# A change to a kernel

A Trainium2 kernel in raw Bass. Each change is traced through the code before it is run; then its result is given, and at the end why.

## The inputs

From the reference program:

~~~python
D_MODEL = 1024
BATCH = 1
SEQ = 256
DEPTH = 2
HEAD_DIM = 64
A_HEADS = 8
A_KV = 2
B_HEADS = 8
B_KV = 2
C_HEADS = 16
D_FF = 2816
GRID_W = 64
Q_BLOCK = 128
WINDOW = 128
NA_KH = 8
NA_KW = 16
ROPE_THETA = 10000.0
EPS = 1e-6
EVEN_IN = (A_HEADS + 2 * A_KV + B_HEADS + 2 * B_KV) * HEAD_DIM
EVEN_OUT = (A_HEADS + B_HEADS) * HEAD_DIM
ODD_IN = 3 * C_HEADS * HEAD_DIM
ODD_OUT = C_HEADS * HEAD_DIM
NEG_INF = -1e30
DEPTH_2 = 1
N_ATTN_HEADS = 8
ATTN_HEAD_DIM = 64
ATTN_WIDTH = N_ATTN_HEADS * ATTN_HEAD_DIM
N_REC_HEADS = 4
REC_HEAD_DIM = 128
REC_WIDTH = N_REC_HEADS * REC_HEAD_DIM
D_MIX = ATTN_WIDTH + REC_WIDTH
IN_COLS = 3 * ATTN_WIDTH + N_ATTN_HEADS + 4 * REC_WIDTH
CONV_WIDTH = 3
FOX_BLOCK = 128
HGRN_CHUNK = 64
LN_EPS = 1e-5
RMS_EPS = 1e-6
DEEPNORM_ALPHA = (2.0 * DEPTH_2) ** 0.25
DEEPNORM_BETA = (8.0 * DEPTH_2) ** -0.25
_drawn_inputs = setup_inputs
def setup_inputs(seed=0):
    out = dict(first_inputs(seed))
    for name, value in second_inputs(seed + 1).items():
        if name != "x":
            out[name + "_2"] = value
    return out
def setup_inputs(seed=0):
    import zlib
    import numpy as np
    out = dict(_drawn_inputs(seed))
    spreads = {}
    factors = {'a_q_norm': 6.509,
     'a_k_norm': 7.196,
     'b_sink': 8.0,
     'c_rel_bias': 3.087,
     'fox_f_bias_2': 4.666,
     'fox_norm_g_2': 3.433,
     'hgrn_norm_g_2': 6.089,
     'ln_mix_b_2': 2.846,
     'conv_b_2': 8.0,
     'ln_ffn_b_2': 2.737}
    for name, (base, spread) in spreads.items():
        noise = np.random.default_rng([zlib.crc32(name.encode()), seed]).standard_normal(out[name].shape)
        drawn = base * np.exp(spread * noise) if base else spread * noise
        out[name] = __import__('jax').numpy.asarray(drawn.astype(out[name].dtype))
    for name, factor in factors.items():
        out[name] = (out[name] * factor).astype(out[name].dtype)
    return out
~~~

## The kernel

This version passes the check below. Parts that the changes do not touch are left out, as marked.

~~~python
from contextlib import ExitStack
import numpy as np
import concourse.bass as bass
from concourse import mybir
F32 = mybir.dt.float32
F32R = mybir.dt.float32r
I32 = mybir.dt.int32
U32 = mybir.dt.uint32
ACT = mybir.ActivationFunctionType
ALU = mybir.AluOpType
AX_X = mybir.AxisListType.X
P = 128
S = 256
TB = S // P
DM = 1024
KC = DM // P
FF = 2816
UNIT = 2048
RING = 3
# ... lines 20 to 25 left out
HD = 64
SCALE = HD ** -0.5
GRID_W = 64
NA_KW = 16
# ... lines 30 to 34 left out
C_IDENT = 0
# ... lines 36 to 42 left out
def constant_table():
# ... lines 44 to 66 left out
    first = np.clip(c - NA_KW // 2, 0, GRID_W - NA_KW)
# ... lines 68 to 76 left out
        for part in range(2):
# ... lines 78 to 82 left out
def build(nc, io, out):
    ctx = ExitStack()
    with ctx:
# ... lines 86 to 91 left out
        def sem(name):
            return ctx.enter_context(nc.semaphore(name))
        raw = [sb(f"raw{n}", [P, UNIT]) for n in range(RING)]
        w_hi = [sb(f"w_hi{n}", [P, UNIT], F32R) for n in range(RING)]
        w_lo = [sb(f"w_lo{n}", [P, UNIT], F32R) for n in range(RING)]
        X = sb("x_tok", [P, TB, DM])
# ... lines 98 to 129 left out
        PS = ctx.enter_context(nc.psum_tensor("ps", [P, 8, 512], F32))
        ident = consts[:, C_IDENT:C_IDENT + P]
# ... lines 132 to 203 left out
        w_landed = [sem(f"w_landed{n}") for n in range(RING)]
        w_hi_ready = sem("w_hi_ready")
        w_lo_ready = sem("w_lo_ready")
# ... lines 207 to 222 left out
        def split_hi(act, n, i=0):
# ... lines 224 to 226 left out
            act.wait_ge(w_landed[slot], 16 * i + 16 * loads(n))
            if n >= RING:
                act.wait_ge(w_released, 3 * i + (n - RING + 1))
            act.activation(w_hi[slot][:, :], raw[slot][:, :], ACT.Copy).then_inc(w_hi_ready, 1)
        def split_lo(dve, n, i=0):
            if isinstance(i, int) and n + 3 * i >= TOTAL_UNITS:
                return
            slot = n % RING
            dve.wait_ge(w_hi_ready, 3 * i + (n + 1))
            dve.tensor_tensor(w_lo[slot][:, :], raw[slot][:, :], w_hi[slot][:, :].bitcast(F32),
                              ALU.subtract).then_inc(w_lo_ready, 1)
# ... lines 238 to 261 stand in the diff
                sp.wait_ge(w_lo_ready, 3 * i + (n - RING + 1))
            sp.dma_start(view(raw[slot]), src).then_inc(w_landed[slot], 16)
        def feat_view(w):
            return w[:, :].rearrange("p (k n) -> p k n", k=KC)
# ... lines 266 to 273 left out
        def load_ranges(sp, n, w, half, cols):
            slot = n % RING
            sp.wait_ge(w_lo_ready, n - RING + 1)
            for a, col in enumerate(cols):
                sp.dma_start(tok_view(raw[slot])[:, :, 256 * a:256 * a + 256],
                             w[half * 512:(half + 1) * 512, col:col + 256].rearrange("(k p) n -> p k n", p=P))\
                  .then_inc(w_landed[slot], 16)
        def down_src(w, row):
            return w[bass.ds(row, 256), :].rearrange("(k p) n -> p k n", p=P)
        def three(mm, o, ahi, alo, bhi, blo, first, last):
            mm(o, ahi, bhi, start=first, stop=False)
# ... lines 285 to 287 left out
        def feat_unit(pe, n, bank, i=0, ready=None, between=None, parts=(0, 1)):
            slot = n % RING
            if 0 in parts:
                pe.wait_ge(w_lo_ready, 3 * i + (n + 1))
            for t in parts:
                if between is not None and t == 1:
                    between(pe)
# ... lines 295 to 303 left out
        def feat_unit_first(pe, n, bank, norm):
# ... lines 305 to 307 left out
            else:
                pe.wait_ge(w_lo_ready, n + 1)
            a, b = feat_view(w_hi[slot]), feat_view(w_lo[slot])
            for half in range(2):
                if n == 0 and half == 1:
                    pe.wait_ge(w_lo_ready, 1)
# ... lines 314 to 337 left out
        def wide_unit(pe, n, bank, i=0, between=None):
            slot = n % RING
            pe.wait_ge(w_hi_ready, 3 * i + (n + 1))
# ... lines 341 to 344 left out
            pe.wait_ge(w_lo_ready, 3 * i + (n + 1))
# ... lines 346 to 348 left out
        def wide_unit_first(pe, n, norm):
            slot = n % RING
            pe.wait_ge(w_lo_ready, n + 1)
# ... lines 352 to 362 left out
        def wide_unit_start(pe, norm):
            for half in range(2):
                ks = range(4 * half, 4 * half + 4)
                pe.wait_ge((start_hi, w_hi_ready)[half], 1)
# ... lines 367 to 370 left out
                pe.wait_ge((start_lo, w_lo_ready)[half], 1)
# ... lines 372 to 374 left out
        def wide_unit_halves(pe, n, norm):
            slot = n % RING
            pe.wait_ge(w_lo_ready, n + 1)
# ... lines 378 to 396 left out
        def feat_unit_halves(pe, n, bank, norm):
            slot = n % RING
            pe.wait_ge(w_lo_ready, n + 1)
# ... lines 400 to 421 left out
        def weight_fill(pe, n, count):
            slot = n % RING
            pe.wait_ge(w_lo_ready, n + 1)
            for _ in range(count):
                pe.matmul(PS[:, 3, :], w_hi[slot][:, 0:P], w_hi[slot][:, 0:512], start=True, stop=True)
        def tok_unit(pe, n, half, banks, ready=None, done=None, between=None, parts=(0, 1), src=None, off=0,
# ... lines 428 to 430 left out
            if 0 in parts:
                pe.wait_ge(w_lo_ready, n + 1)
# ... lines 433 to 447 left out
        def tok_quarters(pe, n, banks, ready, src, pos, phase, order, done):
            slot = n % RING
            hi, lo = src
            if 0 in pos:
                pe.wait_ge(w_lo_ready, n + 1)
# ... lines 453 to 464 left out
        def down_unit(pe, n, first, last_unit, i=0, between=None):
            hi, lo = (gu_last_hi, gu_last_lo) if last_unit else (gu_hi, gu_lo)
            slot = n % RING
            pe.wait_ge(w_lo_ready, 3 * i + (n + 1))
# ... lines 469 to 502 left out
        class LateNorm:
# ... lines 504 to 514 left out
            def x_wait(self, eng, q):
                if self.at:
                    eng.wait_ge(self.x_ready, 4 * self.at - 4 + q + 1)
                else:
                    eng.wait_ge(x_in[QUARTERS[q][1]], 16)
# ... lines 520 to 523 left out
            def pe_turn(self, pe, q):
                tb, half = QUARTERS[q]
                self.x_wait(pe, q)
                if self.banks[q] in self.banks[:q]:
                    pe.wait_ge(self.lo, 16 * self.at + 4 * self.banks.index(self.banks[q]) + 4)
                for k in range(4):
                    kk = 4 * half + k
                    m = pe.transpose(self.sums(q, k), X[:, tb, kk * P:(kk + 1) * P], ident)
                m.then_inc(self.turned, 1)
            def ready(self, pe, k):
                pe.wait_ge(self.lo, 16 * self.at + (5 + k if k < 4 else 9 + k))
            def act_square(self, act, q):
                tb, half = QUARTERS[q]
                self.x_wait(act, q)
                f = slice(half * 512, (half + 1) * 512)
                act.activation(XN[:, tb, f], X[:, tb, f], ACT.Square, scale=1.0 / 32.0,
                               accum_out=ss[:, 2 * half + tb:2 * half + tb + 1]).then_inc(self.square, 1)
            def act_hi(self, act, q):
                tb, half = QUARTERS[q]
                act.wait_ge(self.turned, 4 * self.at + q + 1)
                for k in range(4):
                    kk = 4 * half + k
                    m = act.activation(h_hi[:, kk, tb * P:(tb + 1) * P], self.sums(q, k), ACT.Copy,
                                       scale=self.gain_col(kk))
                m.then_inc(self.hi, 1)
# ... lines 549 to 554 left out
            def dve_lo(self, dve, q):
                tb, half = QUARTERS[q]
                dve.wait_ge(self.hi, 4 * self.at + q + 1)
                for k in range(4):
                    kk = 4 * half + k
                    at = slice(tb * P, (tb + 1) * P)
                    dve.scalar_tensor_tensor(h_lo[:, kk, at], self.sums(q, k), self.gain_col(kk),
                                             h_hi[:, kk, at].bitcast(F32), ALU.mult, ALU.subtract).then_inc(self.lo, 1)
# ... lines 563 to 577 left out
            def pe_wide(self, pe):
                self.wait_rs(pe)
                for tb in range(TB):
                    m = pe.transpose(PS[:, self.wide_bank, tb * P:(tb + 1) * P], rs_tok[:, tb:tb + 1].to_broadcast([P, P]), ident)
                m.then_inc(self.wide_turned, 1)
            def act_wide(self, act):
                act.wait_ge(self.wide_turned, self.wides)
                act.activation(rs_wide[:, :], PS[:, self.wide_bank, 0:S], ACT.Copy).then_inc(self.wide_ready, 1)
# ... lines 586 to 589 left out
        class Norm:
# ... lines 591 to 598 left out
            def pe_turn(self, pe, q):
                tb, half = QUARTERS[q]
                pe.wait_ge(self.normed, self.at * 4 + q + 1)
                for k in range(4):
                    kk = 4 * half + k
                    m = pe.transpose(PS[:, self.banks[q], k * P:(k + 1) * P], self.src[:, tb, kk * P:(kk + 1) * P], ident)
                m.then_inc(self.turned, 1)
# ... lines 606 to 619 left out
            def act(self, act, half=None):
                for q, tb, half in self.quarters(half):
                    act.wait_ge(self.turned, self.at * 4 + q + 1)
                    act.activation(h_hi[:, 4 * half:4 * half + 4, tb * P:(tb + 1) * P],
                                   PS[:, self.banks[q], :].rearrange("p (k t) -> p k t", k=4), ACT.Copy)\
                       .then_inc(self.hi, 1)
            def dve(self, dve, half=None):
                for q, tb, half in self.quarters(half):
# ... lines 628 to 630 left out
                    dve.tensor_tensor(o, PS[:, self.banks[q], :].rearrange("p (k t) -> p k t", k=4), h, ALU.subtract)\
                       .then_inc(self.lo, 1)
                if self.second_unit is not None and half != 0:
                    split_lo(dve, self.second_unit)
        class Ffn:
# ... lines 636 to 645 left out
            def __init__(self, at, name, wg, wu, wd, norm, after, conv=False):
                self.u0, self.b = first_unit[name], at * FF_STEPS
                self.wg, self.wu, self.wd, self.norm, self.conv = wg, wu, wd, norm, conv
                self.after, self.banks_before = after, 3 * at
                if conv:
                    self.tap2 = sem(name + "_tap2")
                    self.tap1 = sem(name + "_tap1")
                    self.a_conv = sem(name + "_a_conv")
                    self.u_conv = sem(name + "_u_conv")
            def sp(self, sp):
# ... lines 656 to 662 stand in the diff
                with sp.Fori(0, FF_STEPS - 2) as i:
                    load_unit(sp, u + 5, feat_src(self.wg, i * 256 + 512), feat_view, i)
                    load_unit(sp, u + 6, feat_src(self.wu, i * 256 + 512), feat_view, i)
                    load_unit(sp, u + 7, down_src(self.wd, i * 256 + 256), down_view, i)
                load_unit(sp, u + 3 * FF_STEPS - 1, down_src(self.wd, FF - 256), down_view)
            def pe(self, pe, following=None):
                u = self.u0
                if self.conv:
                    wide_unit_halves(pe, u, self.norm)
                    self.up(pe, u + 1, 1, 0, None)
                else:
                    if u == 0:
# ... lines 675 to 681 stand in the diff
                down_unit(pe, u + 4, True, False)
                with pe.Fori(0, FF_STEPS - 2) as i:
                    self.up(pe, u + 5, 0, i, i + 2)
                    self.up(pe, u + 6, 1, i, i + 2)
# ... lines 686 to 688 left out
                def turns(pe, q):
                    if q:
                        following.pe_turn(pe, q - 1)
                down_unit(pe, u + 3 * FF_STEPS - 1, False, True, between=None if following is None else turns)
                if following is not None:
                    following.pe_turn(pe, 2)
            def up(self, pe, n, which, i, free, between=None):
                if free is not None:
                    pe.wait_ge(self.gate_added if which == 0 else self.up_added, free + self.b)
                wide_unit(pe, n, 2 * which, i, between=between)
            def act_second_halves(self, act, which, at):
                act.wait_ge(w_released, self.u0 + 1 + which + at)
                o = (conv_u[:, which] if self.conv else (ffn_act, ffn_up)[which]).rearrange("p (t s) -> p t s", t=2)
                act.activation(o, PS[:, 2 * which:2 * which + 2, S:2 * S], ACT.Copy)                   .then_inc((self.gate_second, self.up_second)[which], 1)
            def add_halves(self, dve, which, i):
                dve.wait_ge((self.gate_second, self.up_second)[which], i + (self.b + 1))
                o = (conv_u[:, which] if self.conv else (ffn_act, ffn_up)[which]).rearrange("p (t s) -> p t s", t=2)
                dve.tensor_tensor(o, PS[:, 2 * which:2 * which + 2, 0:S], o, ALU.add)                   .then_inc((self.gate_added, self.up_added)[which], 1)
# ... lines 707 to 729 left out
                m.then_inc(self.a_conv if which == 0 else self.u_conv, 1)
            def act_step(self, act, i, first):
                u, r = self.u0, (0 if first else i - 1)
# ... lines 733 to 745 stand in the diff
                self.act_second_halves(act, 1, at_u)
                if self.conv:
                    self.conv_tap2(act, 1, i)
# ... lines 749 to 755 left out
                if not first and split_first:
                    split_hi(act, u + 6, i=r)
                act.wait_ge(self.gu_done, i + (self.b + 1))
                if not first and not last:
                    act.wait_ge(w_released, u + 3 * r + 5)
                hi = gu_last_hi if last else gu_hi[:, :, :]
                act.activation(hi, ffn_gu.rearrange("p (t s) -> p t s", t=2), ACT.Copy)\
# ... lines 763 to 765 left out
            def act(self, act):
                self.act_step(act, 0, True)
                self.act_step(act, 1, False)
                with act.Fori(1, FF_STEPS - 2) as i:
                    self.act_step(act, i + 1, False)
                self.act_step(act, FF_STEPS - 1, False)
# ... lines 772 to 779 stand in the diff
                    if first:
                        self.norm.wait_wide(dve)
                    dve.wait_ge(self.gate_added, i + (self.b + 1))
                    gate = ffn_act.rearrange("p (t s) -> p t s", t=2)
                    self.norm.scale(dve, gate, gate).then_inc(self.gate_scaled, 1)
                split_lo(dve, u + 3 if first else u + 5, i=r)
                self.add_halves(dve, 1, i)
                if self.conv:
# ... lines 788 to 790 left out
                    if not first:
                        dve.wait_ge(self.gulo_done, i + self.b)
                    dve.tensor_tensor(ffn_gu, ffn_act, ffn_up, ALU.mult).then_inc(self.gu_done, 1)
                else:
                    dve.wait_ge(self.up_added, i + (self.b + 1))
                    dve.wait_ge(self.act_done, i + (self.b + 1))
                    if not first:
# ... lines 798 to 801 left out
                if not first and split_first:
                    split_lo(dve, u + 6, i=r)
                dve.wait_ge(self.guhi_done, i + (self.b + 1))
                hi, lo = (gu_last_hi, gu_last_lo) if last else (gu_hi[:, :, :], gu_lo[:, :, :])
                dve.tensor_tensor(lo, ffn_gu.rearrange("p (t s) -> p t s", t=2), hi.bitcast(F32), ALU.subtract)\
                   .then_inc(self.gulo_done, 1)
                if not split_first:
                    split_lo(dve, u + 6, i=r)
            def dve(self, dve, then=None, following=None):
                self.dve_step(dve, 0, True)
                if not self.conv:
# ... lines 813 to 834 left out
        class OutProj:
# ... lines 836 to 839 left out
            def sp(self, sp):
                for j in range(4):
                    rows = j // 2 if self.passes is None else self.passes[j // 2][0]
# ... lines 843 to 885 left out
        class Proj:
# ... lines 887 to 926 left out
            def pe(self, pe, n, parts=(0, 1)):
# ... lines 928 to 940 left out
                elif isinstance(chunk, Proj.Feat):
                    feat_unit(pe, self.u0 + n, chunk.bank, ready=ready, parts=parts,
                              between=self.norm.pe_wide if self.feat_first and n == 1 else None)
                else:
                    tok_unit(pe, self.u0 + n, j, (chunk.bank, chunk.bank + 1), ready=ready, parts=parts,
                             between=turn if self.late and n == 0 else second_bank if j == 0 and second_free else None)
# ... lines 947 to 950 left out
            def act(self, act, n, split=True):
# ... lines 952 to 959 left out
                if self.late and isinstance(chunk, Proj.Feat):
                    act.wait_ge(self.dve_out, c + 1)
                    act.activation(chunk.out, chunk.scaled, ACT.Copy).then_inc(self.act_out, 1)
# ... lines 963 to 969 left out
                elif chunk.lo is not None:
                    act.activation(chunk.out, src, ACT.Copy).then_inc(self.act_out, 1)
                else:
                    act.activation(chunk.out[:, 0, :], src[:, 0, :], ACT.Copy).then_inc(self.act_out, 1)
            def dve(self, dve, n, split=True):
# ... lines 975 to 996 left out
                if chunk.lo is not None:
                    dve.tensor_tensor(chunk.lo, src, chunk.out.bitcast(F32), ALU.subtract).then_inc(self.dve_out, 1)
# ... lines 999 to 1006 left out
        class Attention:
# ... lines 1008 to 1080 left out
            def pe_turn(self, pe, g):
                pe.wait_ge(self.scaled, g + 1)
                self.pe_blocks(pe, g)
# ... lines 1084 to 1171 left out
            def act_turned(self, act, g):
# ... lines 1173 to 1176 left out
                act.activation(hi[:, 0:n], bank[:, 0:n], ACT.Copy).then_inc(self.pt_hi_ready, 1)
# ... lines 1178 to 1184 left out
            def halves(self, pair):
                for a in range(2):
                    rows = slice(a * HD, (a + 1) * HD)
# ... lines 1188 to 1196 left out
            def act_out(self, act, pair):
                act.wait_ge(self.out_ready, 2 * pair + 2)
                if self.outs is not None:
                    hi, _, src = self.outs(pair)
                    act.activation(hi, src, ACT.Copy).then_inc(self.hi, 1)
# ... lines 1202 to 1217 left out
            def dve_out(self, dve, pair):
                dve.wait_ge(self.hi, pair + 1)
                if self.outs is not None:
                    hi, lo, src = self.outs(pair)
                    dve.tensor_tensor(lo, src, hi.bitcast(F32), ALU.subtract).then_inc(self.lo, 1)
# ... lines 1223 to 1286 left out
        class EvenTurn:
# ... lines 1288 to 1310 left out
            def act_banded_q(self, act):
                self.unit_done(act, 1)
                self.proj.norm.wait_rs(act)
                act.activation(even_q_raw[:, 1, :], PS[:, 7, :], ACT.Copy, scale=rs_tok[:, 1:2]).then_inc(self.banded_q_in, 1)
# ... lines 1315 to 1319 left out
            def act_v(self, act):
                act.wait_ge(self.kv_in, TB)
                for twin in range(2):
                    act.activation(even_v_hi[:, :, :, twin], even_v_src, ACT.Copy).then_inc(self.v_hi, 1)
# ... lines 1324 to 1380 left out
            def pool_v(self, pool):
                for twin in range(2):
                    pool.wait_ge(self.v_hi, twin + 1)
                    pool.tensor_tensor(even_v_lo[:, :, :, twin], even_v_src, even_v_hi[:, :, :, twin].bitcast(F32),
                                       ALU.subtract).then_inc(self.v_lo, 1)
# ... lines 1386 to 1443 left out
            def pe_turn(self, pe, n):
                if n == 0:
                    pe.wait_ge(self.banded_q, 1)
                    pe.wait_ge(self.rotated, 1)
                elif n == 1:
                    pe.wait_ge(self.banded_k, 1)
                else:
                    pe.wait_ge(self.axial, TB)
                    pe.wait_ge(self.att.max_ready, 8)
                    pe.wait_ge(self.att.pt_lo_ready, 8)
                for slot in ((0, 1, 2, 3), (4,), (0, 1, 2, 3, 4))[n]:
                    bank = self.BANKS[slot // 2]
                    for tb in range(TB):
                        m = pe.transpose(PS[:, bank, (slot % 2) * S + tb * P:(slot % 2) * S + (tb + 1) * P],
                                         R[:, tb, slot * P:(slot + 1) * P], ident)
                    if slot % 2 or slot == 4:
                        m.then_inc(self.turned, 1)
# ... lines 1461 to 1467 left out
            def act_turn(self, act, n):
                for at, br, j in self.groups(n):
                    hi, _, src = self.place(br, j)
                    act.wait_ge(self.turned, at + 1)
                    act.activation(hi, src, ACT.Copy).then_inc(self.act_read, 1)
            def dve_turn(self, dve, n):
                for at, br, j in self.groups(n):
                    hi, lo, src = self.place(br, j)
                    dve.wait_ge(self.act_read, at + 1)
                    dve.tensor_tensor(lo, src, hi.bitcast(F32), ALU.subtract).then_inc(self.dve_read, 1)
# ... lines 1478 to 1490 left out
        def stats_of(dve, ready):
            def stats(q, tb, half):
                dve.wait_ge(ready, q + 1)
                dve.bn_stats(bn[:, tb, half, :], X[:, tb, half * 512:(half + 1) * 512]).then_inc(stats_done, 1)
            return stats
        def layer_norm(dve, at, g, b, rows_in, done, norm=None):
# ... lines 1497 to 1546 left out
        class FoxGates:
# ... lines 1548 to 1562 left out
            def pool_load(self, pool):
                pool.wait_ge(bias_masked, 1)
                pool.dma_start(wf, io["w_in_2"][0, :, FA:FA + 8].rearrange("(k p) n -> p k n", p=P)).then_inc(self.wf_in, 16)
# ... lines 1566 to 1570 left out
            def act_wf(self, act):
                act.wait_ge(self.wf_in, 16)
                act.wait_ge(self.wf_zero, 1)
                act.activation(self.groups(wf_hi), self.source(), ACT.Copy).then_inc(self.wf_hi, 1)
            def pool_wf(self, pool):
                pool.wait_ge(self.wf_hi, 1)
                pool.tensor_tensor(self.groups(wf_lo), self.source(), self.groups(wf_hi).bitcast(F32),
                                   ALU.subtract).then_inc(self.wf_lo, 1)
# ... lines 1579 to 1601 left out
            def pe_bias(self, pe, j, o):
                for tb, at in enumerate((0, S)):
                    n = (tb + 1) * P
                    for a in range(2):
                        rows = slice(64 * a, 64 * a + 40)
                        pe.matmul(o[a][:, at:at + n], fox_query[rows, tb * P:(tb + 1) * P], fox_key[rows, j, 0:n],
                                  start=tb == 0, stop=False, skip_group_check=True)
        class Recurrence:
# ... lines 1610 to 1628 left out
            def pool(self, pool):
                pool.memset(hg_st[:, :, :], 0.0).then_inc(self.st_zero, 1)
                pool.wait_ge(self.b_ready, 1)
                for n, m in enumerate((64,) + LEVELS):
# ... lines 1633 to 1643 left out
                    pool.tensor_tensor(d.rearrange("p (c w) -> p c w", w=w), b.rearrange("p (c w) -> p c w", w=w),
                                       ref.to_broadcast([P, 1024 // w, w]), ALU.subtract).then_inc(self.d_ready, 1)
# ... lines 1646 to 1663 left out
            def dve_gates(self, dve):
# ... lines 1665 to 1668 left out
                dve.tensor_tensor(hg_k, hg_k, hg_d, ALU.subtract).then_inc(self.k_arg, 1)
# ... lines 1670 to 1843 left out
        n_ffn1_0 = LateNorm(0, first_unit["ffn1_0"] + 1, 0, wides=1, **after_out)
# ... lines 1845 to 1869 left out
        def even_outs(pair):
            rows = slice((pair % 2) * HD, (pair % 2 + 1) * HD)
# ... lines 1872 to 1878 left out
        def odd_slot(g, slot, tokens):
            rows = slice((g % 2) * HD, (g % 2 + 1) * HD)
            return QK_hi[rows, slot, tokens], odd_lo(slice(slot, slot + 1))[rows, 0, tokens]
        def fox_part(g, slot, lo, tokens):
            rows = slice((g % 2) * HD, (g % 2 + 1) * HD)
# ... lines 1884 to 1905 left out
        def odd_qk(first, j, bank, free):
            at = slice(first + 2 * j, first + 2 * j + 2)
            return Feat((first // 8) * DM + j * 256, bank, free, QK_hi[:, at, :], odd_lo(at), odd_scaled(at))
        def odd_v(c, bank, free):
            f = slice(c * 512, (c + 1) * 512)
            return Tok(2 * DM + c * 512, bank, free, V_hi[:, :, f], odd_v_lo[:, :, f])
        odd_in = Proj("odd_in", io["odd_w_qkv"][0], n_mix_1,
                      [odd_qk(0, 0, 6, 0), odd_qk(8, 0, 7, 0), odd_qk(0, 1, 6, 1), odd_qk(8, 1, 7, 2), odd_v(0, 4, 0),
                       odd_qk(0, 2, 6, 3), odd_qk(8, 2, 7, 4), odd_v(1, 6, (6, 7)), odd_qk(0, 3, 6, 8), odd_qk(8, 3, 7, 8)])
        def rec_feat(col, j, bank, free, slot, lo=None):
            at = slice(slot + 2 * j, slot + 2 * j + 2)
# ... lines 1917 to 1919 left out
        rec_in = Proj("rec_in", io["w_in_2"][0], n_emb,
# ... lines 1921 to 1928 left out
        ffn1_0 = Ffn(0, "ffn1_0", io["ffn1_w_gate"][0], io["ffn1_w_up"][0], io["ffn1_w_down"][0], n_ffn1_0, n_mix_0.x_ready)
        even_out = OutProj("even_out", io["even_w_out"][0], att_even.ready, n_ffn2_0.x_ready, 0, ((6, 7), (5, 1)),
                           passes=((1, (banded_hi, banded_lo)), (0, (h_hi, h_lo))))
        ffn2_0 = Ffn(1, "ffn2_0", io["ffn2_w_gate"][0], io["ffn2_w_up"][0], io["ffn2_w_down"][0], n_ffn2_0, n_ffn1_1.x_ready)
        ffn1_1 = Ffn(2, "ffn1_1", io["ffn1_w_gate"][1], io["ffn1_w_up"][1], io["ffn1_w_down"][1], n_ffn1_1, n_mix_1.x_ready)
        odd_out = OutProj("odd_out", io["odd_w_out"][0], att_odd.ready, n_ffn2_1.x_ready, 1, ((6, 7), (0, 1)),
                          src=(QK_hi[:, 0:KC, :], T_r))
        ffn2_1 = Ffn(3, "ffn2_1", io["ffn2_w_gate"][1], io["ffn2_w_up"][1], io["ffn2_w_down"][1], n_ffn2_1, final_x)
# ... lines 1937 to 1945 stand in the diff
        EVEN_TENSOR = steps("unit-0 unit-1 unit-2 rows-0 unit-3 rope_turn-0 first-4 rope_turn-1 second-4 scores-0 first-5 "
                            "scores-1 second-5 scores-2 turn-0 values-0 turn-1 scores-3 values-1 turn-2 values-2 turn-3 "
                            "rope_turn-2 values-3 scores-4 out_first-0 scores-5 turn-4 out_second-0 scores-6 values-4 turn-5 "
# ... lines 1949 to 1959 left out
        ODD_TENSOR = steps("unit-0 unit-1 unit-2 scores-0 unit-3 unit-4 turn-0 scores-1 unit-5 unit-6 values-0 scores-2 "
                           "turn-1 unit-7 values-1 scores-3 turn-2 unit-8 scores-4 values-2 turn-3 unit-9 scores-5 values-3 "
                           "turn-4 unit-10 unit-11 values-4 turn-5 scores-6 first-0 scores-7 values-5 turn-6 out-0 values-6 "
# ... lines 1963 to 1968 left out
        ODD_VECTOR = steps("split_lo-2 unit-0 unit-1 split_lo-3 max-0 unit-2 split_lo-4 split_lo-5 exp-0 unit-3 split_lo-6 "
                           "max-1 unit-5 exp-1 lo-0 split_lo-7 max-2 lo-1 split_lo-8 unit-6 exp-2 split_lo-9 unit-7 out_lo-0 "
                           "max-3 lo-2 exp-3 max-4 split_lo-10 exp-4 lo-3 out_lo-1 unit-9 out_lo-2 split_lo-11 lo-4 max-5 "
                           "unit-10 split_lo-12 out_lo-3 exp-5 unit-11 split_lo-13 lo-5 max-6 exp-6 out_lo-4 max-7 out_lo-5 "
# ... lines 1973 to 1976 left out
        REC = steps("split_hi-2 split_lo-2 unit-0 fox_gates-0 split_hi-3 fox_z-0 gates_first-0 split_lo-3 unit-1 "
                    "gates-0 split_hi-4 split_lo-4 unit-2 k-0 split_hi-5 chunk_exps-0 fox_chain-0 unit-3 silu_q-0 "
                    "chunks-0 split_lo-5 unit-4 diag-0 mm64-0 read64-0 diag_read-0 split_hi-6 split_lo-6 first-5 "
                    "mm128-0 read128-0 level-0 split_hi-7 split_lo-7 fox_decay-0 second-5 level_mm-0 level-1 "
                    "level_read-0 first-6 scores-0 max-0 exp-0 second-6 level_mm-1 level-2 level_read-1 split_hi-8 "
                    "split_lo-8 first-7 second-7 turn-0 hi-0 lo-0 level_mm-2 level-3 level_read-2 split_hi-9 "
                    "split_lo-9 first-8 values-0 scores-1 max-1 exp-1 second-8 level_mm-3 level-4 level_read-3 turn-1 "
                    "hi-1 lo-1 split_hi-10 split_lo-10 first-9 values-1 second-9 level_mm-4 level-5 level_read-4 "
                    "split_hi-11 split_lo-11 scores-2 max-2 exp-2 first-10 level_mm-5 level_read-5 turn-2 hi-2 lo-2 "
                    "second-10 scores-3 max-3 exp-3 split_hi-12 split_lo-12 unit-11 values-2 turn-3 split_hi-13 "
                    "split_lo-13 hi-3 lo-3 split_hi-14 split_lo-14 silu_gate-0 first-12 values-3 fox_out-0 second-12 "
                    "unit-13 split_hi-15 gated-0 split_lo-15 rec_mm-0 rec_sums-0 rec_out-0 rec_proj-0 proj_first-1 "
                    "gated-1 rec_proj-1 rec_proj-2 rec_proj-3")
        REC_NEEDS = {("scores", 0): 6, ("values", 0): 7, ("scores", 2): 9}
        x_in = [sem(f"x_in{tb}") for tb in range(TB)]
# ... lines 1992 to 2008 left out
        block = ctx.enter_context(nc.Block())
        @block.sync
        def _(sp):
# ... lines 2012 to 2020 stand in the diff
            ffn2_0.sp(sp)
            ffn1_1.sp(sp)
            odd_in.sp(sp)
# ... lines 2024 to 2028 left out
            for q, (tb, half) in enumerate(QUARTERS):
                sp.wait_ge(out_x, q + 1)
                f = slice(half * 512, (half + 1) * 512)
                sp.dma_start(out[0, tb * P:(tb + 1) * P, f], X[:, tb, f]).then_inc(out_stored, 16)
            sp.wait_ge(out_stored, 16 * 4)
        @block.gpsimd
        def _(pool):
            def load_rel(part):
                for b in range(2):
                    src = bass.AP(tensor=io["c_rel_bias"].tensor, offset=8 * part * REL_H * REL_W + (5 - b) * REL_W - 48,
# ... lines 2039 to 2045 stand in the diff
            pool.dma_start(conv_rows[:, 3, :], io["conv_b_2"][0].rearrange("(k n) -> k n", n=P)).then_inc(rows_in, 16)
            pool.dma_start(sink[:, :], io["b_sink"][0].partition_broadcast(P)).then_inc(sink_in, 16)
            pool.memset(no_mask, 0.0).then_inc(even_turn.zeroed, 1)
            pool.memset(fbias[:, :], 0.0).then_inc(fox.zeroed, 1)
            pool.wait_ge(fox.zeroed, 1)
            for g in range(4):
                pool.dma_start(fbias[32 * g:32 * g + 8, :], io["fox_f_bias_2"][0].rearrange("(h a) -> h a", a=1))\
                    .then_inc(fox.bias_in, 16)
            pool.dma_start(qk_gain[:, 0], io["a_q_norm"][0].partition_broadcast(P)).then_inc(even_turn.const, 16)
            pool.dma_start(qk_gain[:, 1], io["a_k_norm"][0].partition_broadcast(P)).then_inc(even_turn.const, 16)
# ... lines 2056 to 2070 left out
            pool.dma_start(mix_gain[:, 0:512], io["fox_norm_g_2"][0].partition_broadcast(P)).then_inc(gain_in, 16)
            pool.dma_start(mix_gain[:, 512:1024], io["hgrn_norm_g_2"][0].partition_broadcast(P)).then_inc(gain_in, 16)
# ... lines 2073 to 2094 left out
            pool.dma_start(rowvec[:, 0, :], io["final_norm"].partition_broadcast(P)).then_inc(vec_in, 16)
            pool.dma_start(rowvec[:, 1, :], io["ln_emb_g_2"].partition_broadcast(P)).then_inc(vec_in, 16)
            pool.dma_start(V[:, 0, :], io["ln_emb_b_2"].partition_broadcast(P)).then_inc(vec_in, 16)
# ... lines 2098 to 2101 left out
            pool.dma_start(rowvec[:, 1, :], io["ln_mix_b_2"][0].partition_broadcast(P)).then_inc(vec2_in, 16)
            rec_out.pool(pool)
            pool.wait_ge(att_fox.out_ready, 8)
            pool.dma_start(rowvec[:, 0, :], io["ln_mix_g_2"][0].partition_broadcast(P)).then_inc(vec2_in, 16)
            pool.wait_ge(n_conv.normed, 3 * 4)
            pool.dma_start(rowvec[:, 0, :], io["ln_ffn_g_2"][0].partition_broadcast(P)).then_inc(vec3_in, 16)
            pool.dma_start(rowvec[:, 1, :], io["ln_ffn_b_2"][0].partition_broadcast(P)).then_inc(vec3_in, 16)
            pool.wait_ge(vec3_in, 32)
        @block.scalar
        def _(act):
            for n, name in enumerate(("ffn1_norm", "mix_norm", "ffn2_norm")):
                act.dma_start(g_rows[16 * n:16 * (n + 1), :], io[name].rearrange("l (k p) -> (l k) p", p=P))\
# ... lines 2114 to 2128 stand in the diff
            act.wait_ge(sink_in, 16)
            for what, n in EVEN_SCALAR:
                if what == "split_hi":
                    split_hi(act, even_in.u0 + n)
# ... lines 2133 to 2191 left out
                    n_gated.act(act, half=n)
                elif what == "rec_proj":
                    rec_proj.act(act, n)
            n_conv.act(act)
# ... lines 2196 to 2208 stand in the diff
            n_mix_0.dve(dve)
            dve.wait_ge(sink_in, 16)
            dlink(dve, dve.tensor_scalar(neg_sink[:, :], sink[:, :], -1.0, None, ALU.mult))
            dve.wait_ge(even_turn.zeroed, 1)
            for what, n in EVEN_VECTOR:
                if what == "split_lo":
                    split_lo(dve, even_in.u0 + n)
                elif what == "rows":
# ... lines 2217 to 2255 left out
            for what, n in REC:
                if what in ("unit", "second"):
                    rec_in.dve(dve, n, split=False)
                elif what == "split_lo":
                    split_lo(dve, rec_in.u0 + n)
# ... lines 2261 to 2288 left out
                elif what == "rec_proj":
                    rec_proj.dve(dve, n, stats_of(dve, mixed_x))
            layer_norm(dve, 1, rowvec[:, 0, :], rowvec[:, 1, :], vec2_in, n_conv.normed, n_conv)
            conv_ffn.dve(dve, stats_of(dve, conv_x))
# ... lines 2293 to 2306 stand in the diff
                    even_turn.pe_unit_ready(pe, n)
                    even_in.pe(pe, n, parts=(0, 1) if what == "unit" else (0,))
                elif what == "second":
                    even_in.pe(pe, n, parts=(1,))
                elif what == "rows":
# ... lines 2312 to 2316 left out
                elif what == "rope_turn":
                    even_turn.pe_turn(pe, n)
# ... lines 2319 to 2405 left out
def kernel(**inputs):
# ... lines 2407 to 2411 left out
    arrays, io = {}, {}
    for name in _INS + ["consts"]:
# ... lines 2414 to 2420 left out
        io[name] = nc.dram_tensor(f"in_{name}_dram", a.shape, _mybir.dt.from_np(a.dtype), kind="ExternalInput").ap()
# ... lines 2422 to 2425 left out
~~~

## The check

Each version is built for the chip and then run in the instruction-level simulator with its race detector on. The run must end, and the outputs must be finite and agree with the reference within bounds. A version can fail by a data race, a semaphore race, a deadlock, NaN or inf, wrong values, a read of memory that it has not written, or a refusal by the build. The simulator fills memory that was never written with NaN and refuses most reads of bytes that still belong to an earlier tile.

## Change 1, to the kernel above

~~~diff
--- before.py
+++ after.py
@@ -238,24 +238,28 @@
         start_in = sem("start_in")
         start_hi = sem("start_hi")
         start_lo = sem("start_lo")
-        def split_hi_start(act, part):
-            f = slice(part * UNIT // 2, (part + 1) * UNIT // 2)
-            act.wait_ge(start_in, 16)
-            act.activation(w_hi[0][:, f], raw[0][:, f], ACT.Copy).then_inc(start_hi, 1)
-        def split_hi_start_pool(pool, part):
-            f = slice(part * UNIT // 2, (part + 1) * UNIT // 2)
-            pool.wait_ge(w_landed[0], 16)
-            pool.tensor_copy(w_hi[0][:, f], raw[0][:, f]).then_inc(w_hi_ready, 1)
-        def split_lo_start(dve, part):
-            f = slice(part * UNIT // 2, (part + 1) * UNIT // 2)
-            dve.wait_ge((start_hi, w_hi_ready)[part], 1)
+        START = [slice(part * UNIT // 2, (part + 1) * UNIT // 2) for part in range(2)]
+        def split_start_pool(pool):
+            f = START[0]
+            pool.wait_ge(start_in, 16)
+            pool.tensor_copy(w_hi[0][:, f], raw[0][:, f]).then_inc(start_hi, 1)
+            pool.wait_ge(start_hi, 1)
+            pool.tensor_tensor(w_lo[0][:, f], raw[0][:, f], w_hi[0][:, f].bitcast(F32),
+                               ALU.subtract).then_inc(start_lo, 1)
+        def split_hi_start(act):
+            f = START[1]
+            act.wait_ge(w_landed[0], 16)
+            act.activation(w_hi[0][:, f], raw[0][:, f], ACT.Copy).then_inc(w_hi_ready, 1)
+        def split_lo_start(dve):
+            f = START[1]
+            dve.wait_ge(w_hi_ready, 1)
+            dve.wait_ge(start_lo, 1)
             dve.tensor_tensor(w_lo[0][:, f], raw[0][:, f], w_hi[0][:, f].bitcast(F32),
-                              ALU.subtract).then_inc((start_lo, w_lo_ready)[part], 1)
-        def load_start(sp, w):
-            for part in range(2):
-                rows = slice(part * DM // 2, (part + 1) * DM // 2)
-                sp.dma_start(feat_view(raw[0])[:, 4 * part:4 * part + 4, :],
-                             w[rows, 0:256].rearrange("(k p) n -> p k n", p=P)).then_inc((start_in, w_landed[0])[part], 16)
+                              ALU.subtract).then_inc(w_lo_ready, 1)
+        def load_start(sp, w, part):
+            rows = slice(part * DM // 2, (part + 1) * DM // 2)
+            sp.dma_start(feat_view(raw[0])[:, 4 * part:4 * part + 4, :],
+                         w[rows, 0:256].rearrange("(k p) n -> p k n", p=P)).then_inc((start_in, w_landed[0])[part], 16)
         def load_unit(sp, n, src, view, i=0):
             slot = n % RING
             if n >= RING:
@@ -656,7 +660,11 @@
                 u = self.u0
                 if u:
                     load_unit(sp, u, feat_src(self.wg, 0), feat_view)
+                else:
+                    sp.wait_ge(start_in, 16)
                 load_unit(sp, u + 1, feat_src(self.wu, 0), feat_view)
+                if not u:
+                    sp.wait_ge(x_in[1], 16)
                 load_unit(sp, u + 2, feat_src(self.wg, 256), feat_view)
                 load_unit(sp, u + 3, feat_src(self.wu, 256), feat_view)
                 load_unit(sp, u + 4, down_src(self.wd, 0), down_view)
@@ -675,7 +683,9 @@
                         wide_unit_start(pe, self.norm)
                     else:
                         wide_unit_first(pe, u, self.norm)
-                    self.up(pe, u + 1, 1, 0, None, between=self.norm.pe_wide)
+                    self.up(pe, u + 1, 1, 0, None, between=self.norm.pe_wide if u else None)
+                    if u == 0:
+                        self.norm.pe_wide(pe)
                 self.up(pe, u + 2, 0, 0, 1)
                 self.up(pe, u + 3, 1, 0, 1)
                 pe.wait_ge(self.gulo_done, self.b + 1)
@@ -733,13 +743,15 @@
                 if first:
                     at_g, at_u = 0, 0
                     split_hi(act, u + 2)
-                    if not self.conv:
+                    if not self.conv and u:
                         self.norm.act_wide(act)
                 else:
                     at_g = 3 * r + 2
                     at_u = 3 * r + 2
                     split_hi(act, u + 4, i=r)
                 self.act_second_halves(act, 0, at_g)
+                if first and u == 0:
+                    self.norm.act_wide(act)
                 if self.conv:
                     self.conv_tap2(act, 0, i)
                 split_hi(act, u + 3 if first else u + 5, i=r)
@@ -772,8 +784,12 @@
                 split_hi(act, self.u0 + 3 * FF_STEPS + 1)
             def dve_step(self, dve, i, first):
                 u, r = self.u0, (0 if first else i - 1)
-                split_lo(dve, u + 2 if first else u + 4, i=r)
-                self.add_halves(dve, 0, i)
+                if first and u == 0:
+                    self.add_halves(dve, 0, i)
+                    split_lo(dve, u + 2)
+                else:
+                    split_lo(dve, u + 2 if first else u + 4, i=r)
+                    self.add_halves(dve, 0, i)
                 if self.conv:
                     self.conv_taps(dve, 0, i)
                 else:
@@ -1937,9 +1953,10 @@
         rec_proj = OutProj("rec_out", io["w_o_2"][0], n_gated.ready, mixed_x, 2, ((4, 5), (6, 7)), alpha=ALPHA)
         w_up = io["w_up_2"][0]
         conv_ffn = Ffn(4, "conv_ffn", w_up[:, 0:FF], w_up[:, FF:2 * FF], io["w_down_2"][0], n_conv, conv_x, conv=True)
+        fill_zero = sem("fill_zero")
         def start_fill(pe, count):
             for n in range(count):
-                pe.transpose(PS[:, 7, 0:P], ident, ident)
+                pe.matmul(PS[:, 7, :], w_hi[1][:, 0:P], w_hi[1][:, 0:512], start=True, stop=True)
         def steps(text):
             return [(what, int(n)) for what, n in (x.split("-") for x in text.split())]
         AXIAL_BY_POOL = False
@@ -2012,9 +2029,11 @@
             for half in range(2):
                 f = slice(half * 512, (half + 1) * 512)
                 if half == 1:
+                    sp.wait_ge(x_in[0], 16)
+                sp.dma_start(X[:, :, f], io["x"][0, :, f].rearrange("(t p) n -> p t n", p=P)).then_inc(x_in[half], 16)
+                if half == 0:
                     sp.dma_start(ident, io["consts"][:, 0:P]).then_inc(ident_in, 16)
-                sp.dma_start(X[:, :, f], io["x"][0, :, f].rearrange("(t p) n -> p t n", p=P)).then_inc(x_in[half], 16)
-            load_start(sp, io["ffn1_w_gate"][0])
+                load_start(sp, io["ffn1_w_gate"][0], half)
             ffn1_0.sp(sp)
             even_in.sp(sp)
             even_out.sp(sp)
@@ -2039,7 +2058,7 @@
                                   ap=[[1, GRID_W], [REL_H * REL_W, 8], [1, REL_N]])
                     pool.dma_start(rel_rows[b * GRID_W:(b + 1) * GRID_W, :].rearrange("p (h n) -> p h n", h=8), src)\
                         .then_inc(bias_in, 16)
-            split_hi_start_pool(pool, 1)
+            split_start_pool(pool)
             pool.wait_ge(w_lo_ready, 4)
             pool.dma_start(consts[:, P:], io["consts"][:, P:C_N]).then_inc(consts_in, 16)
             pool.dma_start(conv_rows[:, 0:3, :], io["conv_w_2"][0].rearrange("a (k n) -> k a n", n=P)).then_inc(rows_in, 16)
@@ -2114,15 +2133,15 @@
                     .then_inc(g_rows_in, 16)
             act.wait_ge(ident_in, 16)
             act.activation(mv[:, :, 0], ident[:, 0:2], ACT.Copy)
+            for q in range(2):
+                n_ffn1_0.act_square(act, q)
             act.wait_ge(g_ready, 1)
-            for part in range(2):
-                n_ffn1_0.act_hi(act, 2 * part)
-                n_ffn1_0.act_hi(act, 2 * part + 1)
-                if part == 0:
-                    split_hi_start(act, part)
+            for q in range(4):
+                n_ffn1_0.act_hi(act, q)
+            split_hi_start(act)
             act.wait_ge(w_hi_ready, 1)
             split_hi(act, 1)
-            for q in range(4):
+            for q in range(2, 4):
                 n_ffn1_0.act_square(act, q)
             ffn1_0.act(act)
             n_mix_0.act(act)
@@ -2196,13 +2215,13 @@
             conv_ffn.act(act)
         @block.vector
         def _(dve):
+            dve.memset(w_hi[1][:, 0:512].bitcast(F32), 0.0).then_inc(fill_zero, 1)
             dve.wait_ge(g_turned, 1)
             dve.tensor_copy(gcol[:, :], PS[:, 6, 0:6 * KC]).then_inc(g_ready, 1)
             dve.wait_ge(g_ready, 1)
-            for part in range(2):
-                n_ffn1_0.dve_lo(dve, 2 * part)
-                n_ffn1_0.dve_lo(dve, 2 * part + 1)
-                split_lo_start(dve, part)
+            for q in range(4):
+                n_ffn1_0.dve_lo(dve, q)
+            split_lo_start(dve)
             split_lo(dve, 1)
             n_ffn1_0.dve_rs(dve)
             ffn1_0.dve(dve, following=n_mix_0)
@@ -2293,14 +2312,16 @@
             layer_norm(dve, 2, rowvec[:, 0, :], rowvec[:, 1, :], vec3_in, out_x)
         @block.tensor
         def _(pe):
+            pe.wait_ge(fill_zero, 1)
+            start_fill(pe, 6)
             pe.wait_ge(ident_in, 16)
-            for q in range(2):
-                n_ffn1_0.pe_turn(pe, q)
+            n_ffn1_0.pe_turn(pe, 0)
             pe.wait_ge(g_rows_in, 16 * 3)
             pe.transpose(PS[:, 6, 0:6 * KC], g_rows, consts[0:6 * KC, C_IDENT:C_IDENT + 6 * KC]).then_inc(g_turned, 1)
+            n_ffn1_0.pe_turn(pe, 1)
+            start_fill(pe, 4)
             for q in range(2, 4):
                 n_ffn1_0.pe_turn(pe, q)
-            start_fill(pe, 8)
             ffn1_0.pe(pe, following=n_mix_0)
             for what, n in EVEN_TENSOR:
                 if what in ("unit", "first"):
~~~

### Trace

1. Hunks in order.
 - Start helpers: Pool now makes w_hi[0] and w_lo[0] columns 0:1024 (start_hi, start_lo). ACT makes w_hi[0] columns 1024:2048 (w_hi_ready). DVE makes the matching w_lo[0] columns (w_lo_ready). `load_start` takes a part.
 - `Ffn.sp`: waits on start_in and x_in[1] when u is 0.
 - `Ffn.pe`: `pe_wide` moves from inside unit 1 to after it.
 - `act_step`: `act_wide` moves behind `act_second_halves(0)`.
 - `dve_step`: `add_halves(0)` moves ahead of `split_lo(2)`.
 - `start_fill`: F32R matmuls of w_hi[1][:, 0:512] into bank 7. New semaphore fill_zero.
 - SP start: new order, with a wait on x_in[0].
 - Pool calls `split_start_pool`.
 - ACT: squares 0 and 1 first, then act_hi 0..3, the start split, split_hi(1), squares 2 and 3.
 - DVE: memset of w_hi[1], dve_lo 0..3, then its split.
 - PE: 6 fills, turn 0, gain transpose, turn 1, 4 fills, turns 2 and 3.

2. Pool's half of unit 0. `pool.wait_ge(start_in, 16)` follows the part-0 DMA, the only increment of start_in. The copy writes w_hi[0][:, 0:1024] and raises start_hi to 1. Pool waits for that itself before `tensor_tensor`, so the same-engine read is ordered by semaphore. All operands are SBUF. The F32R output with a bitcast F32 input is the form that `pool_v` uses. Closed.

3. Can unit 3's DMA overwrite raw[0] while Pool still reads its half? `load_unit` for n=3 waits w_lo_ready >= 1. That increment comes from `split_lo_start`, which has `dve.wait_ge(w_hi_ready, 1)` (ACT's read of part 1 done) and the added `dve.wait_ge(start_lo, 1)` (Pool's subtract done). All readers of raw[0] are covered, and `start_lo` is the line that does it.

4. Counts. w_hi_ready reaches 1 by split_hi_start, 2 by split_hi(1), 3 by split_hi(2), and the first has only one producer. ACT still waits for 1 before split_hi(1). w_lo_ready: 1, 2, 3, and 4 at split_lo(3), which frees Pool's `wait_ge(w_lo_ready, 4)`. w_landed[0] gets its first 16 from part 1 alone, and unit 3 adds to it only after w_lo_ready 1, hence after ACT's wait on 16. No foreign increment can meet a wait.

5. PE reads in `wide_unit_start`: half 0 waits start_hi and start_lo (both Pool), half 1 waits w_hi_ready and w_lo_ready. The halves match: k 0..3 of feat_view are columns 0:1024. lo counts: q 0 and 1 give 8, q 2 and 3 give 16; `ready` wants 5+k up to 8, then 9+k up to 16. These are reached.

6. w_hi[1] as fill data. Writer before first read: DVE memset, fill_zero, `pe.wait_ge(fill_zero, 1)`. The next writer is split_hi(1) on ACT. Could it overwrite columns that the fills still read? ACT has passed act_hi(3), which waits turned >= 4. That increment sits on the last transpose of turn 3, issued behind all ten fills, and the Trainium skill's TensorE page says matmuls start and complete in program order. The memset is ordered with that write through the same chain.

7. Fill shape: stationary 128x128, moving 128x512, output 512 fp32 = 2048 bytes, one bank, the same form as `weight_fill`. Data is zero, so no NaN. The bytes are stored through a bitcast F32 view, and zero has an exact F32R value. Whether the builder objects to an F32R operand stored through an F32 view cannot be settled from printed lines; this stays a residual doubt.

8. Bank 7: are sums of the late norm there? The banks tuple is left out. The old fills wrote bank 7 columns 0:128 directly behind turn 3 with no wait. Sums in bank 7 would have been overwritten or raced there in a version that passes. So the sums lie elsewhere, and fills between turns 1 and 2 disturb nothing; wide fills of the full bank hit the same bank only.

9. Bank 6: turn 1 now follows the gain transpose, while DVE copies bank 6 columns 0:48. Would turn 1 collide? Previously turn 1 preceded that transpose, whose output would have destroyed sums in bank 6 before act_hi (gated by g_ready) read them. Quarter 1 therefore is not in bank 6. Quarters 2 and 3 had no guard against that copy before either, so a first use of bank 6 there is excluded by the same reasoning.

10. Startup deadlock? If a bank repeats, turn 2 waits lo >= 4 or so. dve_lo(0) needs hi 1, which needs turned 1 and g_ready. g_ready needs g_turned, which PE issues before turn 2. Squares 0 and 1 need only x_in[0], a DMA that SP issues first. ACT's gain DMAs are issued earlier. SP's waits x_in[0], start_in, x_in[1] each name a DMA already issued. No cycle.

11. Squares 0 and 1 earlier: they write XN and their ss columns and read X after x_in[0]. The square count still ends at 4. Whether XN shares bytes with another start buffer such as g_rows is in left-out lines, and no printed line suggests it.

12. The wide move. PE: unit 0, unit 1 (needs w_hi_ready 2, w_lo_ready 2), then `wait_rs`, transposes, wide_turned. DVE: split_lo(1), dve_rs (squares 2 and 3 come before `ffn1_0.act`), add_halves(0). ACT: split_hi(2), second halves at w_released >= 1, then act_wide, then split_hi(3). DVE add_halves(0) needs gate_second 1, available before act_wide; split_lo(2) needs w_hi_ready 3, already given. `wait_wide` then gets wide_ready. PE's unit 2 waits gate_added 1, which needs nothing beyond unit 0. The chain runs forward.

13. Does the wide bank get overwritten before ACT's later read? It is not 0..3, or the old mid-unit-1 transpose would have damaged unit sums. Units 2 and 3 use banks 0..3. down_unit waits gulo_done, which follows gate_scaled, which follows wait_wide. Ordered. Second halves read banks 0 and 1 while PE writes 2 and 3, and unit 2 waits for gate_added.

14. Steps beyond the first, and Ffns with u nonzero, keep the old order: `between=self.norm.pe_wide if u else None`, `not self.conv and u`, and the else branch in dve_step. conv has u nonzero, so `first and u == 0` leaves it out.

15. Weighing: no printed fault is found. The riskiest new access is Pool's late read of raw[0], closed by `dve.wait_ge(start_lo, 1)`; next is the w_hi[1] fill, closed by turned >= 4. The residual doubts are an F32R build check and hidden aliasing of XN. The forecast is a pass.

Verdict before the run: it passes the check (chance of passing: 82 in 100).

### Result

The version passed the check. It also gave the right result on a Trainium2 chip.

## Why change 1 passed

A near version failed with a data race:

~~~text
RaceCondition: Single-core race (core 0)
WRITE(raw0) without proper synchronization with prior op READ(raw0) which is Pool instruction #7, but this WRITE is only synchronized with Pool instructions through #4. The current op is SDMA packets on HWDGE queue of SP (qSPDynamicHW) engines 0,1,2,3,4,5,6,7,8,9,10,11,12,13,14,15 (#7 on engine 0).
Prior Instruction I-401 :  PL TensorTensor wait:S[start_hi]>=1 out=[dt.float32r@w_lo0_set:[[2048, 128], [1, 1024]]] in=[dt.float32@raw0_set:[[2048, 128], [1, 1024]], dt.float32@w_hi0_set:[[2048, 128], [1, 1024]]] op=AluOpType.subtract  update:S[start_lo]++1
[cut]
~~~

From that version to this one:

~~~diff
--- before.py
+++ after.py
@@ -254,4 +254,5 @@
             f = START[1]
             dve.wait_ge(w_hi_ready, 1)
+            dve.wait_ge(start_lo, 1)
             dve.tensor_tensor(w_lo[0][:, f], raw[0][:, f], w_hi[0][:, f].bitcast(F32),
                               ALU.subtract).then_inc(w_lo_ready, 1)
~~~

The riskiest point is the reuse of `raw[0]`. Pool's subtract in `split_start_pool` reads its columns 0:1024. Unit 3 has slot 3 % 3 = 0, and its DMA waits only for `w_lo_ready` >= 3 - 3 + 1 = 1. DVE's `split_lo_start` gives that first increment. Its wait `w_hi_ready` >= 1 covers ACT's read of the other half and says nothing of Pool. The added `dve.wait_ge(start_lo, 1)` makes the increment follow Pool's subtract. Pool's earlier copy is covered too, since Pool waits for `start_hi` before subtracting.

The near version differs only by lacking that line. Its message names I-401, the Pool subtract that reads `raw0` and raises `start_lo`, and an SP DMA write of `raw0` synchronized with Pool only through #4 while the read is #7. That the write is unit 3's load is likely; the message gives no unit. PE's wait on `start_lo` did not help, because the SP wait does not pass through that wait of PE.

The rule comes from the message and the code: a DMA may overwrite bytes that compute instructions of other engines read only when the waits behind it, or an all-engine barrier, cover every such reader. The near version on a chip: not run.

The trace in hindsight. The forecast was right. Step 3 decided it: it asked whether unit 3's DMA could overwrite `raw[0]` and named the exact line that the near version lacked. Step 12 overstates one point: "PE's unit 2 waits gate_added 1, which needs nothing beyond unit 0". On the DVE queue `add_halves(0)` stands behind `split_lo(dve, 1)` and `n_ffn1_0.dve_rs(dve)`, and the ACT part it needs stands behind squares 2 and 3 and `split_hi(act, u + 2)`; none of these waits for PE's matmuls of unit 2, so the chain still runs forward. The result settles step 7's doubt over the F32R operand stored through an F32 view, and step 11's over aliasing of `XN`. Steps 8, 9 and 13 inferred left-out bank numbers from the passing order.

To carry over. When half of a buffer's split moves to another engine, check that the semaphore the refill DMA waits on also follows that engine's last read, as a second producer's count alone does not cover it.
